# A change to a kernel

A Trainium2 kernel in Tile. Each change is traced through the code before it is run; then its result is given, and at the end why.

## The inputs

From the reference program:

~~~python
D_MODEL = 1024
BATCH = 1
SEQ = 256
DEPTH = 1
D_A = D_MODEL
K_A = 3
D_B = D_MODEL
K_B = 31
N_MEM = 256
N_HEADS = 4
HEAD_DIM = D_MODEL // N_HEADS
D_ATT = N_HEADS * HEAD_DIM
N_BRANCH = 3
D_FF = 2816
K_F = 3
EPS = 1e-6
IN_SPLITS = (3 * D_A, 3 * D_A + 2 * D_B, 3 * D_A + 2 * D_B + D_ATT)
D_IN = 3 * D_A + 2 * D_B + D_ATT + N_BRANCH * D_MODEL
DEPTH_2 = 2
GRID_W = 64
HEAD_DIM_2 = 64
Q_BLOCK = 128
ROPE_THETA = 10000.0
A_HEADS = 8
A_KV_HEADS = 2
B_HEADS = 8
B_Q_RANK = 384
B_KV_RANK = 256
B_NOPE = 64
B_ROPE = 32
B_V = 64
C_HEADS = 16
C_WIN_ROWS = 8
C_WIN_COLS = 16
D_FF_2 = 4 * D_MODEL
A_Q = A_HEADS * HEAD_DIM_2
A_KV = A_KV_HEADS * HEAD_DIM_2
EVEN_SPLITS = (A_Q, A_Q + A_KV, A_Q + 2 * A_KV, A_Q + 2 * A_KV + B_Q_RANK,
               A_Q + 2 * A_KV + B_Q_RANK + B_KV_RANK)
EVEN_IN = A_Q + 2 * A_KV + B_Q_RANK + B_KV_RANK + B_ROPE
MIX_WIDTH = A_HEADS * HEAD_DIM_2 + B_HEADS * B_V
C_WIDTH = C_HEADS * HEAD_DIM_2
N_EVEN = (DEPTH_2 + 1) // 2
def setup_inputs(seed=0):
    out = dict(first_inputs(seed))
    for name, value in second_inputs(seed + 1).items():
        if name != "x":
            out[name + "_2"] = value
    return out
def setup_inputs(seed=0):
    import zlib
    import numpy as np
    out = dict(_drawn_inputs(seed))
    spreads = {}
    factors = {'norm_mem_g': 8.0,
     'b_gate': 8.0,
     'conv_b_bias': 3.004,
     'ln_b_g': 6.469,
     'ln_b_b': 6.22,
     'norm_ffn_g': 3.825,
     'norm_mix_2': 3.0,
     'ev_a_q_norm_2': 8.0,
     'ev_a_k_norm_2': 8.0,
     'ev_b_q_norm_2': 8.0,
     'ev_b_kv_norm_2': 8.0,
     'od_rpb_2': 5.035}
    for name, (base, spread) in spreads.items():
        noise = np.random.default_rng([zlib.crc32(name.encode()), seed]).standard_normal(out[name].shape)
        drawn = base * np.exp(spread * noise) if base else spread * noise
        out[name] = __import__('jax').numpy.asarray(drawn.astype(out[name].dtype))
    for name, factor in factors.items():
        out[name] = (out[name] * factor).astype(out[name].dtype)
    return out
~~~

## The kernel

This version passes the check below. Parts that the changes do not touch are left out, as marked.

~~~python
from contextlib import ExitStack
import concourse.bass as bass
import concourse.tile as tile
from concourse import mybir
from concourse._compat import with_exitstack
F32 = mybir.dt.float32
F32R = mybir.dt.float32r
AF = mybir.ActivationFunctionType
ALU = mybir.AluOpType
AX = mybir.AxisListType
PSUM = bass.MemoryType.PSUM
EPS = 1e-6
LOOK = 3
RAW = 4
UNIT = 2048
SLACK = 0.0
BURST = 3
HYB = 3
LAG = 2
EARLY = ((16, 0, 0), (17, 0, 1), (18, 1, 0), (19, 1, 1))
PIECES = {0: 4, 1: 4, 2: 2, 3: 2}
VEC_PARTS = [
    ("norm_mem_g", 8), ("norm_mix_g", 8), ("conv_b_w", 248), ("conv_b_bias", 8), ("conv_a_w", 24),
    ("b_gate", 24), ("ln_b_g", 8), ("ln_b_b", 8), ("norm_ffn_g", 8), ("conv_ffn_w", 132),
    ("norm_final_g", 8), ("norm_mix_2", 16), ("ev_b_q_norm_2", 3), ("ev_b_kv_norm_2", 2), ("norm_ffn_2", 16),
]
VEC_AT = {}
# ... lines 28 to 31 left out
NVEC = _n
# ... lines 33 to 48 left out
        for cb in range(2):
# ... lines 50 to 59 left out
        for cb in range(2):
# ... lines 61 to 67 left out
        for cb in range(2):
# ... lines 69 to 71 left out
def ffn_order(l):
    o = [("fup", l, 0), ("fup", l, 1)]
    for u in range(2, 16):
        o += [("fup", l, u), ("fdown", l, (u - 2) % 2, (u - 2) // 2)]
    o += [("fdown", l, 0, 7), ("fdown", l, 1, 7)]
    return o
@with_exitstack
def kernel_body(ctx: ExitStack, tc: tile.TileContext, a: dict, out: bass.AP):
    nc = tc.nc
    pe, act, dve, pool = nc.tensor, nc.scalar, nc.vector, nc.gpsimd
    const = ctx.enter_context(tc.tile_pool(name="const", bufs=1))
    p_raw = ctx.enter_context(tc.tile_pool(name="raw", bufs=RAW))
    p_hi = ctx.enter_context(tc.tile_pool(name="hi", bufs=LOOK + 1))
    p_lo = ctx.enter_context(tc.tile_pool(name="lo", bufs=LOOK + 1))
    p_big = ctx.enter_context(tc.tile_pool(name="big", bufs=9))
    p_scr = ctx.enter_context(tc.tile_pool(name="scr", bufs=10))
    p_sm = ctx.enter_context(tc.tile_pool(name="sm", bufs=8))
    p_ps = ctx.enter_context(tc.tile_pool(name="ps", bufs=8, space=PSUM))
    ctx.enter_context(tc.manual_schedule())
    def big(shape=(128, 8, 256), dt=F32):
        return p_big.tile(list(shape), dt, tag="big", name="big")
    def scr(shape=(128, 2, 256), dt=F32):
        return p_scr.tile(list(shape), dt, tag="scr", name="scr")
    def small(n, name="sm"):
        return p_sm.tile([128, n], F32, tag="sm", name=name)
    def ps(shape=(128, 2, 256)):
        return p_ps.tile(list(shape), F32, tag="ps", name="ps")
    def unit_src(key):
        k = key[0]
        if k in ("kvk", "win", "wa", "wb", "wc", "up", "uq", "odqk"):
            return a[k][key[1]]
        if k in ("kvv", "wo", "down", "evin", "evout", "odv", "odout"):
            return a[k][key[1], key[2]]
        if k == "evin2":
            return a[k][key[1]]
        if k in ("down5", "ukv"):
            return a[k]
        if k == "fup":
            return a["fup"][key[1], key[2]]
        return a["fdown"][key[1], key[2], key[3]]
    order = unit_order()
    st = {"i": 0, "load": 0, "split": 0}
    raws, parts = {}, {}
    def load_to(n):
        while st["load"] < min(n, len(order)):
            i = st["load"]
            src = unit_src(order[i])
            w = src.shape[1]
            t = p_raw.tile([128, UNIT], F32, tag="raw", name="raw")
            np_ = PIECES.get(i, 1) if i else 0
            for q in range(np_):
                nc.sync.dma_start(out=t[:, q * w // np_:(q + 1) * w // np_], in_=src[:, q * w // np_:(q + 1) * w // np_])
            raws[i] = (t, w)
            st["load"] += 1
            if i == 1:
                nc.sync.dma_start(out=X, in_=a["x"].rearrange("(t p) c -> p t c", p=128))
    def split_to(n):
        while st["split"] < min(n, len(order)):
            i = st["split"]
            load_to(i + 1)
            t, w = raws.pop(i)
            hi = p_hi.tile([128, UNIT], F32R, tag="hi", name="hi")
            lo = p_lo.tile([128, UNIT], F32R, tag="lo", name="lo")
            np_ = PIECES.get(i, 1) if i else 0
            for q in range(np_):
                sl = slice(q * w // np_, (q + 1) * w // np_)
                act.copy(hi[:, sl], t[:, sl])
                dve.tensor_sub(lo[:, sl], t[:, sl], hi[:, sl].bitcast(F32))
            parts[i] = (hi[:, :w], lo[:, :w])
            st["split"] += 1
    bg = []
    spent = {"pe": 0.0, "dve": 0.0}
    def background(most=BURST):
        n = 0
        while bg and (n < most and spent["dve"] < spent["pe"] + SLACK or most < 0):
            if next(bg[0], 0) == 0:
                bg.pop(0)
            n += 1
        spent["dve"] = max(spent["dve"], spent["pe"] - 1.0)
    def pump():
        split_to(st["i"] + LOOK)
        load_to(st["i"] + LOOK + RAW)
    later = []
    def flush():
        todo, later[:] = later[:], []
        for f in todo:
            f()
    def take(key, ahead=True):
        i = st["i"]
        assert order[i] == key, (order[i], key)
        if ahead:
            split_to(i + 1 + LOOK)
            load_to(i + 1 + LOOK + RAW)
        else:
            split_to(i + 1)
        st["i"] += 1
        spent["pe"] += 5.25
        spent["dve"] += 2.2
        flush()
        background()
        return parts.pop(i)
    def mm3(out_, sh, sl, mh, ml, first, last):
        pe.matmul(out_, lhsT=sh, rhs=mh, start=first, stop=False)
        pe.matmul(out_, lhsT=sh, rhs=ml, start=False, stop=False)
        pe.matmul(out_, lhsT=sl, rhs=mh, start=False, stop=last)
    def a_mm(out_, w, c, xh, xl, k0, k1, K=8):
        wh, wl = (v.rearrange("p (k c) -> p k c", k=K) for v in w)
        for k in range(k0, k1):
            mm3(out_, wh[:, k, c * 128:(c + 1) * 128], wl[:, k, c * 128:(c + 1) * 128],
                xh[:, k, :], xl[:, k, :], k == 0, k == K - 1)
    def a_unit(key, xh, xl):
        w = take(key)
        p = ps()
        for c in range(2):
            a_mm(p[:, c, :], w, c, xh, xl, 0, 8)
        return p
    def b_mm(out_, w, K, xh, xl, k0, t, first, last, c0=0, cols=None):
        wh, wl = (v.rearrange("p (k c) -> p k c", k=K) for v in w)
        n = wh.shape[2] if cols is None else cols
        for k in range(K):
            mm3(out_, xh[:, k0 + k, t * 128:(t + 1) * 128], xl[:, k0 + k, t * 128:(t + 1) * 128],
                wh[:, k, c0:c0 + n], wl[:, k, c0:c0 + n], first and k == 0, last and k == K - 1)
    ident = const.tile([128, 128], F32, name="ident")
    flip = const.tile([128, 128], F32, name="flip")
    vecs = const.tile([128, NVEC], F32, name="vecs")
    ones = const.tile([128, 128], F32, name="ones")
    nhalf = const.tile([128, 16], F32, name="nhalf")
    X = const.tile([128, 2, 1024], F32, name="X")
    ropeC = const.tile([128, 2, 64], F32, name="ropeC")
    ropeS = const.tile([128, 2, 64], F32, name="ropeS")
    ropeC2 = const.tile([128, 2, 32], F32, name="ropeC2")
    ropeS2 = const.tile([128, 2, 32], F32, name="ropeS2")
    gq = const.tile([128, 64], F32, name="gq")
    gk = const.tile([128, 64], F32, name="gk")
    mask = const.tile([128, 64], F32, name="mask")
    def vec(name, k):
        c = VEC_AT[name] + k
        return vecs[:, c:c + 1]
# ... lines 210 to 223 left out
    def power(out_, in_):
        n = in_.shape[-1]
        pool.tensor_tensor(out_, in_, nhalf[:, :n], op=ALU.pow)
    def split_g(hi, lo, src, g):
        act.activation(hi, src, AF.Copy, scale=g)
        dve.scalar_tensor_tensor(lo, src, g, hi.bitcast(F32), op0=ALU.mult, op1=ALU.subtract)
    def split(hi, lo, src):
        act.copy(hi, src)
        dve.tensor_sub(lo, src, hi.bitcast(F32))
    def transposes(src, chunks, sink, idn=None):
        for g in range(0, len(chunks), 4):
            got = []
            for q in range(g, min(g + 4, len(chunks)), 2):
                p = ps()
                for c, ch in enumerate(chunks[q:q + 2]):
                    for t in range(2):
                        pe.transpose(p[:, c, t * 128:(t + 1) * 128], src(t, ch), ident if idn is None else idn)
                    got.append((c, ch, p[:, c, :]))
            for c, ch, p in sorted(got, key=lambda v: v[0]):
                sink(ch, p)
    def new_xT():
        return big(dt=F32R), big(dt=F32R)
    def t_resid(cb, xh, xl, gcol):
        def sink(ch, p):
            split_g(xh[:, ch, :], xl[:, ch, :], p, gcol(ch))
        transposes(lambda t, ch: X[:, t, ch * 128:(ch + 1) * 128], [cb * 4 + i for i in range(4)], sink)
    def row_scale(r, n=None):
        p = ps((128, 256))
        for t in range(2):
            pe.matmul(p[:, t * 128:(t + 1) * 128], lhsT=r[:, t:t + 1].to_broadcast([128, 128]), rhs=ident, start=True, stop=True)
        return p
    def rms(ssq, dst):
        v = ssq.rearrange("p (t c) -> p t c", t=2)
        pool.tensor_tensor(dst, v[:, :, 0], v[:, :, 1], op=ALU.add)
        pool.tensor_scalar(dst, dst, EPS, None, op0=ALU.add)
        power(dst, dst)
    def token_rms(parts, dst):
        p = ps((128, 2, 2))
        for t in range(2):
            pe.matmul(p[:, t, :], lhsT=parts[:, t * 128:(t + 1) * 128], rhs=ones[:, 0:2], start=True, stop=True)
        dve.tensor_scalar(dst, p[:, :, 0], EPS, None, op0=ALU.add)
        power(dst, dst)
# ... lines 266 to 303 left out
    def sink_x(ch, p):
        split_g(xh[:, ch, :], xl[:, ch, :], p, vec("norm_mix_g", ch))
# ... lines 306 to 311 left out
    act.activation(sq, memT, AF.Square, scale=1.0 / 32)
    sqs = scr((128, 256))
    dve.tensor_reduce(sqs, sq.rearrange("p c t -> p t c"), axis=AX.X, op=ALU.add)
    rm = const.tile([128, 2], F32, name="rm")
    def value_unit(cb, kq):
        w = take(("kvv", cb, kq))
        if kq == 0:
            vps[:] = [ps((128, 512)) for _ in range(2)]
        for t in range(2):
            b_mm(vps[t], w, 4, mh, ml, kq * 4, t, kq == 0, kq == 1)
            if kq:
                act.activation(vM[:, t, cb * 512:(cb + 1) * 512], vps[t], AF.Copy, scale=rm[:, t:t + 1])
# ... lines 324 to 326 left out
    def taps(i):
        ch = (2 * i, 2 * i + 1)
        both = slice(2 * i, 2 * i + 2)
        def w(k, c):
            return vec("conv_b_w", k * 8 + c)
        def product(k):
            t = scr()
            s = 30 - k
            for n, c in enumerate(ch):
                act.activation(t[:, n, s:], ub[:, c, :256 - s], AF.Copy, scale=w(k, c))
            return t
# ... lines 338 to 342 left out
        for k in range(29, -1, -1):
            s = 30 - k
            if k % HYB:
                wait.append((s, product(k)))
                if len(wait) > 1:
                    s0, t = wait.pop(0)
                    dve.tensor_tensor(cv[:, both, s0:], cv[:, both, s0:], t[:, :, s0:], op=ALU.add)
                    spent["dve"] += 0.57
# ... lines 351 to 360 left out
    Rm = const.tile([128, 256], F32, name="Rm")
# ... lines 362 to 378 left out
    for cb in range(2):
# ... lines 380 to 387 left out
        mx = small(2)
        dve.tensor_reduce(mx, s, axis=AX.X, op=ALU.max)
# ... lines 390 to 414 left out
    heads = [cross_head(h) for h in range(4)]
    def cross_step(i):
        for h in range(4):
            if 0 <= i - h < 3:
                next(heads[h])
# ... lines 420 to 431 left out
        pv = a_unit(("win", 8 + i), xh, xl)
        gv = scr()
        dve.tensor_tensor(gv, pv, gc, op=ALU.mult)
        spent["dve"] += 2.2
        ca = scr()
        def first_tap(gv=gv, ca=ca, i=i):
            for c in range(2):
                act.activation(ca[:, c, :], gv[:, c, :], AF.Copy, scale=vec("conv_a_w", 16 + 2 * i + c))
# ... lines 440 to 454 left out
    merged = big()
    def gate(u, j, dst):
        p = a_unit(("win", u + j), xh, xl)
        for c in range(2):
            act.activation(dst[:, c, :], p[:, c, :], AF.Sigmoid, bias=vec("b_gate", (u - 24) * 2 + 2 * j + c))
    def merge(i, p, sg, first=False):
        m = merged[:, 2 * i:2 * i + 2, :]
        if first:
            dve.tensor_tensor(m, p, sg, op=ALU.mult)
            spent["dve"] += 0.6
        else:
            tm = scr()
            dve.tensor_tensor(tm, p, sg, op=ALU.mult)
            dve.tensor_tensor(m, m, tm, op=ALU.add)
            spent["dve"] += 1.2
# ... lines 470 to 485 left out
    act.activation(mu, mean, AF.Copy, scale=1.0 / 1024)
    dve.tensor_tensor(cv, cv, mu.unsqueeze(1).to_broadcast([128, 8, 256]), op=ALU.subtract)
    sq = big()
    act.activation(sq, cv, AF.Square, scale=1.0 / 32)
# ... lines 490 to 504 left out
        dve.tensor_tensor(c2, c2, Rl.unsqueeze(1).to_broadcast([128, 2, 256]), op=ALU.mult)
# ... lines 506 to 521 left out
    def accumulators():
        return {(cb, t): ps((128, 512)) for cb in range(2) for t in range(2)}
    def resid(acc, cb, t, ssq, scale=None, between=None):
        xs = X[:, t, cb * 512:(cb + 1) * 512]
        if scale is None:
            dve.tensor_tensor(xs, acc[cb, t], xs, op=ALU.add)
        else:
            dve.scalar_tensor_tensor(xs, acc[cb, t], scale[:, t:t + 1], xs, op0=ALU.mult, op1=ALU.add)
        if between is not None:
            between()
        jk = scr((128, 512))
        act.activation(jk, xs, AF.Square, scale=1.0 / 32, accum_out=ssq[:, 2 * t + cb:2 * t + cb + 1])
    def last_pair(mm0, mm1, acc, ssq, gcol, scale=None):
        nh, nl = new_xT()
        for t in range(2):
            mm0(t)
            resid(acc, 0, t, ssq, scale)
        mm1(0)
        resid(acc, 1, 0, ssq, scale)
        t_resid(0, nh, nl, gcol)
        mm1(1)
        resid(acc, 1, 1, ssq, scale, pump)
        return nh, nl
    def out_units(name, xh, xl, acc, kq):
        for cb in range(2):
            w = take((name, cb, kq))
            for t in range(2):
                b_mm(acc[cb, t], w, 4, xh, xl, kq * 4, t, kq == 0, False)
    def out_last(name, xh, xl, acc, ssq, gcol, kq=1, **kw):
        w = {}
        def mm(cb):
            def go(t):
                if t == 0:
                    w[cb] = take((name, cb, kq), ahead=cb == 0)
                b_mm(acc[cb, t], w[cb], 4, xh, xl, kq * 4, t, False, True)
            return go
        return last_pair(mm(0), mm(1), acc, ssq, gcol, **kw)
    def first_pair(keys, xh, xl, gcol):
# ... lines 560 to 565 left out
        w.append(take(keys[1], ahead=False))
# ... lines 567 to 573 left out
        return pp
    def first_b(key, outs, xh, xl, gcol):
        w = take(key, ahead=False)
        for t in range(2):
            b_mm(outs[t], w, 4, xh, xl, 0, t, True, False)
            if t == 0:
                t_resid(1, xh, xl, gcol)
                pump()
    acc = accumulators()
# ... lines 583 to 586 left out
    gfin = big((128, 1024))
    nc.sync.dma_start(out=gfin, in_=a["gfin1"].to_broadcast([128, 1024]))
    first = first_pair([("up", 0), ("up", 11)], xh, xl, gcol)
    r1 = small(2)
    rms(ssq, r1)
    pR = row_scale(r1)
# ... lines 593 to 617 left out
    def group(ch):
        g = ch // 8
        if g not in grp:
            grp[g] = new_xT()
        gh, gl = grp[g]
        return gh, gl, ch % 8
    acc = accumulators()
# ... lines 625 to 644 left out
    def mm5(cb):
        return lambda t: b_mm(acc[cb, t], w5, 2, gh, gl, 4, t, False, True, cb * 512, 512)
    gmix = const.tile([128, 8], F32, name="gmix")
# ... lines 648 to 658 left out
    rf = small(2)
    rms(ssq, rf)
    s2 = small(2)
    for t in range(2):
        yg = big((128, 1024))
        dve.tensor_tensor(yg, X[:, t, :], gfin, op=ALU.mult)
        act.activation(yg, yg, AF.Square, scale=1.0 / 32, accum_out=s2[:, t:t + 1])
    rr = small(2)
    pool.tensor_tensor(rr, rf, rf, op=ALU.mult)
    pool.tensor_tensor(s2, s2, rr, op=ALU.mult)
    pool.tensor_scalar(s2, s2, EPS, None, op0=ALU.add)
    power(s2, s2)
    pool.tensor_tensor(s2, s2, rf, op=ALU.mult)
    def z_unit(key, kq, outs):
        w = take(key)
        for t in range(2):
            b_mm(outs[t], w, 4, xh, xl, kq * 4, t, kq == 0, kq == 1)
    z = [big((128, 1440)) for _ in range(2)]
    z_unit(("evin2", 0), 0, zc[1])
    z_unit(("evin", 1, 1), 1, zc[0])
    for t in range(2):
        act.activation(z[t][:, 512:1024], zc[0][t], AF.Copy, scale=s2[:, t:t + 1])
    z_unit(("evin2", 1), 1, zc[1])
    for t in range(2):
        act.activation(z[t][:, 1024:1440], zc[1][t], AF.Copy, scale=s2[:, t:t + 1])
    zq = [ps((128, 512)) for _ in range(2)]
    z_unit(("evin", 0, 0), 0, zq)
    rc = const.tile([128, 2, 2], F32, name="rc")
    for t in range(2):
        jk = scr((128, 512))
        act.activation(jk[:, 0:384], z[t][:, 768:1152], AF.Square, accum_out=rc[:, t, 0:1])
        act.activation(jk[:, 0:256], z[t][:, 1152:1408], AF.Square, accum_out=rc[:, t, 1:2])
    pool.tensor_scalar(rc[:, :, 0], rc[:, :, 0], 1.0 / 384, EPS, op0=ALU.mult, op1=ALU.add)
    pool.tensor_scalar(rc[:, :, 1], rc[:, :, 1], 1.0 / 256, EPS, op0=ALU.mult, op1=ALU.add)
    pool.tensor_tensor(rc, rc, nhalf[:, 0:4].rearrange("p (t c) -> p t c", t=2), op=ALU.pow)
    cT = new_xT()
    def sink_c(ch, p):
        g = vec("ev_b_q_norm_2", ch) if ch < 3 else vec("ev_b_kv_norm_2", ch - 3)
        split_g(cT[0][:, ch, :], cT[1][:, ch, :], p, g)
    transposes(lambda t, ch: z[t][:, 768 + ch * 128:896 + ch * 128], list(range(5)), sink_c)
    tabs = []
    for g in (gq, gk):
        tc_ = const.tile([128, 2, 64], F32, name=f"tc{len(tabs)}")
        ts_ = const.tile([128, 2, 64], F32, name=f"ts{len(tabs)}")
        pool.tensor_tensor(tc_, ropeC, g.unsqueeze(1).to_broadcast([128, 2, 64]), op=ALU.mult)
        g4 = g.rearrange("p (h s i) -> p h s i", h=2, s=2)
        for t in range(2):
            s4 = ropeS[:, t, :].rearrange("p (h s i) -> p h s i", h=2, s=2)
            o4 = ts_[:, t, :].rearrange("p (h s i) -> p h s i", h=2, s=2)
            for s in range(2):
                pool.tensor_tensor(o4[:, :, s, :], s4[:, :, s, :], g4[:, :, 1 - s, :], op=ALU.mult)
        tabs += [tc_, ts_]
    def rotate(dst, src, C, S, heads, d, tmp, tmp2, view=None):
        i = d // 4
        dve.tensor_tensor(tmp, src, C.unsqueeze(1).to_broadcast([128, heads, d]), op=ALU.mult)
        s4, x4, o4 = (v.rearrange(r, b=2, s=2) for v, r in ((S, "p (b s i) -> p b s i"), (src, "p h (b s i) -> p h b s i"), (tmp2, "p h (b s i) -> p h b s i")))
        for b in range(2):
            for s in range(2):
                dve.tensor_tensor(o4[:, :, b, s, :], x4[:, :, b, 1 - s, :], s4[:, b, s, :].unsqueeze(1).to_broadcast([128, heads, i]), op=ALU.mult)
        if view is None:
            dve.tensor_tensor(dst, tmp, tmp2, op=ALU.add)
        else:
            u = view.shape[1]
            t4, u4 = (v.rearrange("p (u b) d -> p u b d", u=u) for v in (tmp, tmp2))
            for n in range(u):
                dve.tensor_tensor(view[:, n], t4[:, n], u4[:, n], op=ALU.add)
    def head_rms(c0, heads, dst):
        for t in range(2):
            sqt = scr((128, heads * 64))
            act.activation(sqt, z[t][:, c0:c0 + heads * 64], AF.Square, scale=0.125)
            dve.tensor_reduce(dst[:, t, :], sqt.rearrange("p (h d) -> p h d", h=heads), axis=AX.X, op=ALU.add)
        pool.tensor_scalar(dst, dst, EPS, None, op0=ALU.add)
        pool.tensor_tensor(dst, dst, nhalf[:, 0:2 * heads].rearrange("p (t h) -> p t h", t=2), op=ALU.pow)
    rk = const.tile([128, 2, 2], F32, name="rk")
    head_rms(512, 2, rk)
    kA, kTA = scr((128, 2, 128)), const.tile([128, 256], F32, name="kTA")
    qB, kB = big((128, 2, 768)), big((128, 2, 768))
    for t in range(2):
        zk = z[t][:, 512:640].rearrange("p (h d) -> p h d", h=2)
        tk, tl = scr((128, 2, 64)), scr((128, 2, 64))
        rotate(tk, zk, tabs[2][:, t, :], tabs[3][:, t, :], 2, 64, tk, tl)
        dve.tensor_tensor(kA[:, t, :].rearrange("p (h d) -> p h d", h=2), tk, rk[:, t, :].unsqueeze(2).to_broadcast([128, 2, 64]), op=ALU.mult)
    for t in range(2):
        ta, tb = scr((128, 1, 32)), scr((128, 1, 32))
        rotate(ta, z[t][:, 1408:1440].unsqueeze(1), ropeC2[:, t, :], ropeS2[:, t, :], 1, 32, ta, tb)
        dve.tensor_copy(kB[:, t, :].rearrange("p (h d) -> p h d", h=8)[:, :, 64:96], ta.to_broadcast([128, 8, 32]))
    z_unit(("evin", 0, 1), 1, zq)
    for t in range(2):
        act.activation(z[t][:, 0:512], zq[t], AF.Copy, scale=s2[:, t:t + 1])
    both = big()
    qTA = both[:, 0:4, :]
    vB = both[:, 4:8, :].rearrange("p a b -> p (a b)").rearrange("p (t c) -> p t c", t=2)
    qA = big((128, 2, 512))
    rq, nq = const.tile([128, 2, 8], F32, name="rq"), const.tile([128, 2, 8], F32, name="nq")
    head_rms(0, 8, rq)
    pool.tensor_scalar(rq, rq, 0.125, None, op0=ALU.mult)
    pool.tensor_scalar(nq, rq, -1.0, None, op0=ALU.mult)
    for t in range(2):
        ta, tb = scr((128, 8, 64)), scr((128, 8, 64))
        zh = z[t][:, 0:512].rearrange("p (h d) -> p h d", h=8)
        qv = qA[:, t, :].rearrange("p (b u d) -> p u b d", b=4, u=2)
        rotate(ta, zh, tabs[0][:, t, :], tabs[1][:, t, :], 8, 64, ta, tb, qv)
    for u in range(2):
        w = take(("uq", u))
        for t in range(2):
            p = ps((128, 384))
            b_mm(p, w, 3, cT[0], cT[1], 0, t, True, True)
            act.activation(qB[:, t, u * 384:(u + 1) * 384], p, AF.Copy, scale=rc[:, t, 0:1])
    pk = ps((128, 256))
    for t in range(2):
        pe.transpose(pk[:, t * 128:(t + 1) * 128], kA[:, t, :], ident)
    act.copy(kTA, pk)
    w = take(("ukv",))
    for cb in range(2):
        for t in range(2):
            p = ps((128, 512))
            b_mm(p, w, 2, cT[0], cT[1], 3, t, True, True, cb * 512, 512)
            pv = p.rearrange("p (h d) -> p h d", h=4)
            act.activation(kB[:, t, :].rearrange("p (h d) -> p h d", h=8)[:, 4 * cb:4 * cb + 4, 0:64], pv[:, :, 0:64], AF.Copy, scale=rc[:, t, 1:2])
            act.activation(vB[:, t, cb * 256:(cb + 1) * 256].rearrange("p (h d) -> p h d", h=4), pv[:, :, 64:128], AF.Copy, scale=rc[:, t, 1:2])
    def sink_q(ch, p):
        act.copy(qTA[:, ch, :], p)
    transposes(lambda t, ch: qA[:, t, ch * 128:(ch + 1) * 128], [0, 1, 2, 3], sink_q)
    class Head:
        def __init__(self, q, k, v, pos, neg, o, slot, sums, bias=None):
            self.a = (q, k, v, pos, neg, o, slot, sums, bias)
        def scores(self):
            q, k, v, pos, neg, o, slot, sums, bias = self.a
            s = ps()
            for t in range(2):
                pe.matmul(s[:, t, :], lhsT=q(t), rhs=k, start=True, stop=True)
            mx = small(2)
            self.p = scr()
            src = s
            if bias is None:
                dve.tensor_reduce(mx, s, axis=AX.X, op=ALU.max)
            else:
                src = scr()
                for t in range(2):
                    dve.tensor_tensor_reduce(out=src[:, t, :], in0=s[:, t, :], in1=bias[:, t, :], scale=1.0, scalar=-3.0e38, op0=ALU.add, op1=ALU.max, accum_out=mx[:, t:t + 1])
            if isinstance(neg, float):
                dve.tensor_scalar(mx, mx, neg, None, op0=ALU.mult)
            else:
                dve.tensor_tensor(mx, mx, neg, op=ALU.mult)
            for t in range(2):
                act.activation(self.p[:, t, :], src[:, t, :], AF.Exp, bias=mx[:, t:t + 1], scale=pos(t), accum_out=sums[:, t, slot:slot + 1])
        def turn(self, copy):
            p = ps()
            for t in range(2):
                for m in range(2):
                    pe.transpose(p[:, m, t * 128:(t + 1) * 128], self.p[:, t, m * 128:(m + 1) * 128], ident)
            self.pt = scr()
            copy(self.pt, p)
        def values(self):
            q, k, v, pos, neg, o, slot, sums, bias = self.a
            for t in range(2):
                for m in range(2):
                    pe.matmul(o[:, t, slot, :], lhsT=self.pt[:, m, t * 128:(t + 1) * 128], rhs=v(m), start=m == 0, stop=m == 1)
    groups = {}
    def head_group(g):
        if g not in groups:
            groups[g] = (ps((128, 2, 4, 64)), p_sm.tile([128, 2, 4], F32, tag="sm", name="sums"))
        return groups[g]
    def attention(n, make, fill, oT, idn=None):
        heads, ready = {}, []
        def turn_out():
            if ready:
                g, mf = ready.pop(0)
                def sink(ch, p):
                    split(oT[0][:, 2 * g + ch, :], oT[1][:, 2 * g + ch, :], p)
                transposes(lambda t, ch: mf[:, t, ch * 128:(ch + 1) * 128], [0, 1], sink, idn)
        for i in range(n + 2 * LAG):
            if i < n:
                heads[i] = make(i)
                heads[i].scores()
            if 0 <= i - LAG < n:
                heads[i - LAG].turn(act.copy if i % 3 == 0 else dve.tensor_copy)
            turn_out()
            j = i - 2 * LAG
            if 0 <= j < n:
                heads[j].values()
                if j % 4 == 3:
                    o, sums = groups.pop(j // 4)
                    dve.reciprocal(sums, sums)
                    m = scr((128, 2, 4, 64))
                    dve.tensor_tensor(m, o, sums.unsqueeze(3).to_broadcast([128, 2, 4, 64]), op=ALU.mult)
                    ready.append((j // 4, m.rearrange("p t h d -> p t (h d)")))
            fill(i)
        turn_out()
    oT = new_xT()
    qTB, kTB = big(), big()
    def make_e(h):
        o, sums = head_group(h // 4)
        if h < 8:
            b = 64 * (h // 4)
            return Head(lambda t: qTA[b:b + 64, h % 4, t * 128:(t + 1) * 128], kTA[b:b + 64, :],
                        lambda m: z[m][:, 640 + b:704 + b], lambda t: rq[:, t, h:h + 1], nq[:, :, h], o, h % 4, sums)
        h -= 8
        return Head(lambda t: qTB[0:96, h, t * 128:(t + 1) * 128], kTB[0:96, h, :],
                    lambda m: vB[:, m, h * 64:(h + 1) * 64], lambda t: 96 ** -0.5, -(96 ** -0.5), o, h % 4, sums)
    acc = {}
    def fill_e(i):
        if i == 0:
            for t in range(2):
                qv = qB[:, t, :].rearrange("p (h d) -> p h d", h=8)[:, :, 64:96]
                ta, tb = scr((128, 8, 32)), scr((128, 8, 32))
                rotate(qv, qv, ropeC2[:, t, :], ropeS2[:, t, :], 8, 32, ta, tb)
        if i in (2, 3, 4, 5):
            hp = i - 2
            for src, dst in ((kB, kTB), (qB, qTB)):
                p = ps()
                for c in range(2):
                    for t in range(2):
                        pe.transpose(p[0:96, c, t * 128:(t + 1) * 128], src[:, t, (2 * hp + c) * 96:(2 * hp + c + 1) * 96], ident)
                if src is kB:
                    act.copy(dst[0:96, 2 * hp:2 * hp + 2, :], p[0:96])
                else:
                    dve.tensor_copy(dst[0:96, 2 * hp:2 * hp + 2, :], p[0:96])
        if i in (6, 7):
            t = i - 6
            dve.scalar_tensor_tensor(X[:, t, :], X[:, t, :], rf[:, t:t + 1], gfin, op0=ALU.mult, op1=ALU.mult)
        early(i, "evout", oT)
    def early(i, name, oT):
        for step, cb, t in EARLY:
            if i == step:
                if t == 0:
                    for n in range(2):
                        acc[cb, n] = ps((128, 512))
                    acc["w"] = take((name, cb, 0))
                b_mm(acc[cb, t], acc["w"], 4, oT[0], oT[1], 0, t, True, False)
    attention(16, make_e, fill_e, oT)
    ssq = small(4)
    gcol = lambda ch: vec("norm_ffn_2", ch)
    xh, xl = out_last("evout", oT[0], oT[1], acc, ssq, gcol)
    def relu_ffn(l, xh, xl, ssq, gcol, next_ssq, next_gcol, side):
        first = first_pair([("fup", l, 0), ("fup", l, 1)], xh, xl, gcol)
        r = small(2)
        v = ssq.rearrange("p (t c) -> p t c", t=2)
        pool.tensor_tensor(r, v[:, :, 0], v[:, :, 1], op=ALU.add)
        pool.tensor_scalar(r, r, EPS, None, op0=ALU.add)
        power(r, r)
        r2 = const.tile([128, 2], F32, name=f"r2_{l}")
        pool.tensor_tensor(r2, r, r, op=ALU.mult)
        grp = {}
        def group(ch):
            if ch // 8 not in grp:
                grp[ch // 8] = new_xT()
            gh, gl = grp[ch // 8]
            return gh, gl, ch % 8
        def post(u, p):
            s = scr()
            gh, gl, o = group(2 * u)
            if isinstance(p, list):
                for c in range(2):
                    act.activation(s[:, c, :], p[c], AF.Relu)
            else:
                act.activation(s, p, AF.Relu)
            dve.tensor_tensor(s, s, s, op=ALU.mult)
            split(gh[:, o:o + 2, :], gl[:, o:o + 2, :], s)
        post(0, first[0])
        post(1, first[1])
        acc = accumulators()
        for u in range(2, 16):
# ... lines 922 to 930 left out
        def mm(cb):
            def go(t):
                if t == 0:
                    w[cb] = take(("fdown", l, cb, 7), ahead=cb == 0)
                b_mm(acc[cb, t], w[cb], 4, gh, gl, o, t, False, True)
            return go
        if next_gcol is not None:
            return last_pair(mm(0), mm(1), acc, next_ssq, next_gcol, scale=r2)
        for t in range(2):
# ... lines 940 to 945 left out
    ssq2 = small(4)
    gcol2 = lambda ch: vec("norm_mix_2", 8 + ch)
    xh, xl = relu_ffn(0, xh, xl, ssq, gcol, ssq2, gcol2, lambda u: None)
    ssq, gcol = ssq2, gcol2
    gfin = big((128, 1024))
    nc.sync.dma_start(out=gfin, in_=a["gfin2"].to_broadcast([128, 1024]))
    bias = {}
    def load_bias(h):
        b = scr()
        for t in range(2):
            for r in range(2):
                src = bass.AP(a["rpb"].tensor, (h * 15 + 6 - 2 * t + r) * 127, [[1, 64], [127, 4], [1, 64]])
                nc.sync.dma_start(out=b[64 * r:64 * r + 64, t, :].rearrange("p (r c) -> p r c", r=4), in_=src)
        for t in range(2):
            b3 = b[:, t, :].rearrange("p (r c) -> p r c", r=4)
            pool.tensor_tensor(b3, b3, mask.unsqueeze(1).to_broadcast([128, 4, 64]), op=ALU.add)
        bias[h] = b
    vO = big((128, 2, 1024))
    vp = [ps((128, 512)) for _ in range(2)]
    first_b(("odv", 0, 0), vp, xh, xl, gcol)
    rn = small(2)
    rms(ssq, rn)
    load_bias(0)
    load_bias(1)
    def v_half(cb, kq, t, w):
        b_mm(vp[t], w, 4, xh, xl, kq * 4, t, kq == 0, kq == 1)
        if kq:
            act.activation(vO[:, t, cb * 512:(cb + 1) * 512], vp[t], AF.Copy, scale=rn[:, t:t + 1])
    w = take(("odv", 0, 1))
    for t in range(2):
        v_half(0, 1, t, w)
    pR = row_scale(rn)
    Rk, Rq = R1, const.tile([128, 256], F32, name="Rq")
    act.copy(Rk, pR)
    act.activation(Rq, pR, AF.Copy, scale=0.125)
    qO, kO = big(), big()
    def qk_half(n, c, w):
        p = ps((128, 256))
        a_mm(p, w, c, xh, xl, 0, 8)
        if n >= 4:
            dve.tensor_tensor(kO[:, 2 * (n - 4) + c, :], p, Rk, op=ALU.mult)
            return
        for t in range(2):
            sl = slice(t * 128, (t + 1) * 128)
            dve.tensor_tensor(qO[:, 2 * n + c, sl][:, ::-1], p[:, sl], Rq[:, sl], op=ALU.mult)
    for n in (0, 4, 1, 5):
        w = take(("odqk", n))
        for c in range(2):
            qk_half(n, c, w)
    oT = new_xT()
    acc = {}
    halves = [(("odqk", n), c) for n in (2, 6, 3, 7) for c in range(2)] + [(("odv", 1, kq), t) for kq in range(2) for t in range(2)]
    def make_o(h):
        if h + 2 < 16:
            load_bias(h + 2)
        o, sums = head_group(h // 4)
        b = 64 * (h % 2)
        return Head(lambda t: qO[b:b + 64, h // 2, t * 128:(t + 1) * 128], kO[b:b + 64, h // 2, :],
                    lambda m: vO[:, m, h * 64:(h + 1) * 64], lambda t: 1.0, -1.0, o, h % 4, sums, bias.pop(h))
    def fill_o(i):
        if i < len(halves):
            key, n = halves[i]
            if n == 0:
                acc["w"] = take(key)
                if key[0] == "odv" and key[2] == 0:
                    vp[:] = [ps((128, 512)) for _ in range(2)]
            if key[0] == "odv":
                v_half(1, key[2], n, acc["w"])
            else:
                qk_half(key[1], n, acc["w"])
        early(i, "odout", oT)
    attention(16, make_o, fill_o, oT, flip)
    ssq = small(4)
    gcol = lambda ch: vec("norm_ffn_2", 8 + ch)
    xh, xl = out_last("odout", oT[0], oT[1], acc, ssq, gcol)
    ssq2 = small(4)
    def finish(u):
        t = u - 16
# ... lines 1024 to 1026 left out
        rl = small(1)
        pool.tensor_tensor(rl, ssq2[:, 2 * t:2 * t + 1], ssq2[:, 2 * t + 1:2 * t + 2], op=ALU.add)
        pool.tensor_scalar(rl, rl, EPS, None, op0=ALU.add)
        power(rl, rl)
        dve.tensor_tensor(xa, xa, gfin[:, 0:512], op=ALU.mult)
        act.activation(xa, xa, AF.Copy, scale=rl)
        dve.scalar_tensor_tensor(xb, xb, rl, gfin[:, 512:1024], op0=ALU.mult, op1=ALU.mult)
        rows = out[t * 128:(t + 1) * 128, :]
        nc.sync.dma_start(out=rows[:, 0:512], in_=xa)
        nc.sync.dma_start(out=rows[:, 512:1024], in_=xb)
    relu_ffn(1, xh, xl, ssq, gcol, ssq2, None, finish)
def _layout(inputs):
    import numpy as np
    g = {k: np.asarray(v) for k, v in inputs.items()}
    d = {}
    def pack_a(w, n=256):
        K, C = w.shape
        return w.reshape(K // 128, 128, C // n, n).transpose(2, 1, 0, 3).reshape(C // n, 128, K // 128 * n)
    def pack_b(w, n=512, kq=4):
        K, C = w.shape
        return w.reshape(K // (128 * kq), kq, 128, C // n, n).transpose(3, 0, 2, 1, 4).reshape(C // n, K // (128 * kq), 128, kq * n)
    def rows(w):
        return w.reshape(-1, 128).T
# ... lines 1050 to 1062 left out
    d["evin2"] = pack_b(ev[:, 1024:], 416)[0]
    d["uq"] = pack_a(g["ev_b_w_uq_2"][0], 384)
    d["ukv"] = pack_a(g["ev_b_w_ukv_2"][0], 1024)[0]
    d["evout"] = pack_b(g["ev_w_out_2"][0])
    d["odqk"] = pack_a(g["od_w_qkv_2"][0][:, :2048])
    d["odv"] = pack_b(g["od_w_qkv_2"][0][:, 2048:])
    d["odout"] = pack_b(g["od_w_out_2"][0])
    d["fup"] = np.stack([pack_a(w) for w in g["ffn_w_up_2"]])
    d["fdown"] = np.stack([pack_b(w) for w in g["ffn_w_down_2"]])
    d["gfin1"] = g["norm_final_g"].reshape(1, 1024)
    d["gfin2"] = g["final_norm_2"].reshape(1, 1024)
    d["gq"] = g["ev_a_q_norm_2"].reshape(1, 64)
    d["gk"] = g["ev_a_k_norm_2"].reshape(1, 64)
    d["rpb"] = np.pad(g["od_rpb_2"][0], ((0, 0), (0, 0), (48, 48)), constant_values=-1e30)
    d["ident"] = np.eye(128, dtype=np.float32)
    d["flip"] = np.eye(128, dtype=np.float32)[::-1]
    t = np.arange(256)
    qc = 63 - np.arange(128) % 64
    cs = np.clip(qc - 8, 0, 48)
    kc = np.arange(64)
    inside = (kc[None, :] >= cs[:, None]) & (kc[None, :] < cs[:, None] + 16)
    d["mask"] = np.where(inside, 0.0, -1e30).astype(np.float32)
    for n, w in (("", 64), ("2", 32)):
        h = w // 2
        inv = (np.float32(10000.0) ** (-np.arange(0, h, 2, dtype=np.float32) / np.float32(h))).astype(np.float32)
        c, s = [], []
        for pos in (t // 64, t % 64):
            ang = pos[:, None].astype(np.float32) * inv[None, :]
            c += [np.cos(ang), np.cos(ang)]
            s += [-np.sin(ang), np.sin(ang)]
        for m, v in (("ropeC", c), ("ropeS", s)):
            d[m + n] = np.concatenate(v, axis=1).astype(np.float32).reshape(2, 128, w).transpose(1, 0, 2)
    return {k: np.ascontiguousarray(v) for k, v in d.items()}
def kernel(**inputs):
    import concourse.bacc as _bacc
    import concourse.tile as _tile
    from concourse import mybir as _mybir
    from concourse.bass_utils import run_bass_kernel_spmd as _run
    nc = _bacc.Bacc("TRN2", target_bir_lowering=False, num_devices=1)
    arrays, args = {}, {}
    for name, v in _layout(inputs).items():
        arrays[f"in_{name}_dram"] = v
        args[name] = nc.dram_tensor(f"in_{name}_dram", v.shape, _mybir.dt.from_np(v.dtype), kind="ExternalInput").ap()
    out = nc.dram_tensor("out_0_dram", (256, 1024), F32, kind="ExternalOutput").ap()
# ... lines 1107 to 1111 left out
~~~

## The check

Each version is built for the chip and then run in the instruction-level simulator with its race detector on. The run must end, and the outputs must be finite and agree with the reference within bounds. A version can fail by a data race, a semaphore race, a deadlock, NaN or inf, wrong values, a read of memory that it has not written, or a refusal by the build. The simulator fills memory that was never written with NaN and refuses most reads of bytes that still belong to an earlier tile. Tile gives a tile its slot at its first write; tiles of one tag take their slots in the order in which the code first writes them, while other ready work may be reordered; a deadlock over slots is found when the kernel is built. The race detector takes semaphore waits and drains, with what follows from them, as order. Queue order serves between TensorE's matmuls and transposes, except in the row-tile case below; on another engine it does not order a compute instruction's write after an earlier compute instruction's read, whatever the distance. It also counts as data races, when nothing orders them, two engines on one PSUM bank and 32-partition quadrant, reads included; two matmuls from different row tiles of one tiling mode into one bank and quadrant; and two Pool instructions in which different Q7 cores both read or both write the same 16 partitions, the cores being counted from each operand's start partition. A wait on an engine's compute instruction covers its earlier compute instructions. Most reads of SBUF or PSUM bytes last written under another tensor's name are refused, padding included.

## Change 1, to the kernel above

~~~diff
--- before.py
+++ after.py
@@ -16,8 +16,15 @@
 SLACK = 0.0
 BURST = 3
 HYB = 3
-LAG = 2
+LT, LV = 2, 2
+ORDER = 'stov'
 EARLY = ((16, 0, 0), (17, 0, 1), (18, 1, 0), (19, 1, 1))
+PART = 2
+E_FIRST = 1
+KB_AT = (1, 1, 2, 3)
+QB_AT = (4, 5, 6, 7)
+ROT_AT = (2, 3)
+RES_AT = (17, 18)
 PIECES = {0: 4, 1: 4, 2: 2, 3: 2}
 VEC_PARTS = [
     ("norm_mem_g", 8), ("norm_mix_g", 8), ("conv_b_w", 248), ("conv_b_bias", 8), ("conv_a_w", 24),
@@ -125,20 +132,53 @@
             st["load"] += 1
             if i == 1:
                 nc.sync.dma_start(out=X, in_=a["x"].rearrange("(t p) c -> p t c", p=128))
+    now = []
+    def open_unit():
+        i = st["split"]
+        load_to(i + 1)
+        t, w = raws.pop(i)
+        hi = p_hi.tile([128, UNIT], F32R, tag="hi", name="hi")
+        lo = p_lo.tile([128, UNIT], F32R, tag="lo", name="lo")
+        now[:] = [t, hi, lo, w, 0, 0]
+    def high(n):
+        t, hi, lo, w, a0, _ = now
+        a1 = min(a0 + n, 8)
+        if a1 > a0:
+            sl = slice(a0 * w // 8, a1 * w // 8)
+            act.copy(hi[:, sl], t[:, sl])
+            now[4] = a1
+    def low(n):
+        t, hi, lo, w, a1, b0 = now
+        b1 = min(b0 + n, a1)
+        if b1 > b0:
+            sl = slice(b0 * w // 8, b1 * w // 8)
+            dve.tensor_sub(lo[:, sl], t[:, sl], hi[:, sl].bitcast(F32))
+            now[5] = b1
+        if b1 == 8:
+            parts[st["split"]] = (hi[:, :w], lo[:, :w])
+            st["split"] += 1
+            now.clear()
     def split_to(n):
         while st["split"] < min(n, len(order)):
+            if not now:
+                open_unit()
             i = st["split"]
-            load_to(i + 1)
-            t, w = raws.pop(i)
-            hi = p_hi.tile([128, UNIT], F32R, tag="hi", name="hi")
-            lo = p_lo.tile([128, UNIT], F32R, tag="lo", name="lo")
-            np_ = PIECES.get(i, 1) if i else 0
-            for q in range(np_):
-                sl = slice(q * w // np_, (q + 1) * w // np_)
-                act.copy(hi[:, sl], t[:, sl])
-                dve.tensor_sub(lo[:, sl], t[:, sl], hi[:, sl].bitcast(F32))
-            parts[i] = (hi[:, :w], lo[:, :w])
-            st["split"] += 1
+            if i == 0:
+                parts[0] = now[1], now[2]
+                st["split"] = 1
+                now.clear()
+                continue
+            while now:
+                high(8 // PIECES.get(i, 1))
+                low(8)
+    def trickle(n=PART):
+        if now:
+            low(n)
+        if not now and st["split"] < min(st["i"] + LOOK, len(order)):
+            open_unit()
+        if now:
+            high(n)
+        load_to(st["split"] + RAW)
     bg = []
     spent = {"pe": 0.0, "dve": 0.0}
     def background(most=BURST):
@@ -691,6 +731,8 @@
     pool.tensor_scalar(rc[:, :, 0], rc[:, :, 0], 1.0 / 384, EPS, op0=ALU.mult, op1=ALU.add)
     pool.tensor_scalar(rc[:, :, 1], rc[:, :, 1], 1.0 / 256, EPS, op0=ALU.mult, op1=ALU.add)
     pool.tensor_tensor(rc, rc, nhalf[:, 0:4].rearrange("p (t c) -> p t c", t=2), op=ALU.pow)
+    rq2 = const.tile([128, 2], F32, name="rq2")
+    pool.tensor_scalar(rq2, rc[:, :, 0], -(96 ** -0.5), None, op0=ALU.mult)
     cT = new_xT()
     def sink_c(ch, p):
         g = vec("ev_b_q_norm_2", ch) if ch < 3 else vec("ev_b_kv_norm_2", ch - 3)
@@ -759,26 +801,28 @@
         qv = qA[:, t, :].rearrange("p (b u d) -> p u b d", b=4, u=2)
         rotate(ta, zh, tabs[0][:, t, :], tabs[1][:, t, :], 8, 64, ta, tb, qv)
     for u in range(2):
-        w = take(("uq", u))
+        w = take(("uq", u), ahead=u == 0)
         for t in range(2):
             p = ps((128, 384))
             b_mm(p, w, 3, cT[0], cT[1], 0, t, True, True)
-            act.activation(qB[:, t, u * 384:(u + 1) * 384], p, AF.Copy, scale=rc[:, t, 0:1])
+            act.activation(qB[:, t, u * 384:(u + 1) * 384], p, AF.Copy, scale=rq2[:, t:t + 1])
     pk = ps((128, 256))
     for t in range(2):
         pe.transpose(pk[:, t * 128:(t + 1) * 128], kA[:, t, :], ident)
     act.copy(kTA, pk)
-    w = take(("ukv",))
-    for cb in range(2):
-        for t in range(2):
-            p = ps((128, 512))
-            b_mm(p, w, 2, cT[0], cT[1], 3, t, True, True, cb * 512, 512)
-            pv = p.rearrange("p (h d) -> p h d", h=4)
-            act.activation(kB[:, t, :].rearrange("p (h d) -> p h d", h=8)[:, 4 * cb:4 * cb + 4, 0:64], pv[:, :, 0:64], AF.Copy, scale=rc[:, t, 1:2])
-            act.activation(vB[:, t, cb * 256:(cb + 1) * 256].rearrange("p (h d) -> p h d", h=4), pv[:, :, 64:128], AF.Copy, scale=rc[:, t, 1:2])
+    w = take(("ukv",), ahead=False)
+    def ukv(cb, t):
+        p = ps((128, 512))
+        b_mm(p, w, 2, cT[0], cT[1], 3, t, True, True, cb * 512, 512)
+        pv = p.rearrange("p (h d) -> p h d", h=4)
+        act.activation(kB[:, t, :].rearrange("p (h d) -> p h d", h=8)[:, 4 * cb:4 * cb + 4, 0:64], pv[:, :, 0:64], AF.Copy, scale=rc[:, t, 1:2])
+        act.activation(vB[:, t, cb * 256:(cb + 1) * 256].rearrange("p (h d) -> p h d", h=4), pv[:, :, 64:128], AF.Copy, scale=rc[:, t, 1:2])
+    ukv(0, 0)
+    ukv(0, 1)
     def sink_q(ch, p):
         act.copy(qTA[:, ch, :], p)
     transposes(lambda t, ch: qA[:, t, ch * 128:(ch + 1) * 128], [0, 1, 2, 3], sink_q)
+    ukv(1, 0)
     class Head:
         def __init__(self, q, k, v, pos, neg, o, slot, sums, bias=None):
             self.a = (q, k, v, pos, neg, o, slot, sums, bias)
@@ -790,15 +834,14 @@
             mx = small(2)
             self.p = scr()
             src = s
-            if bias is None:
-                dve.tensor_reduce(mx, s, axis=AX.X, op=ALU.max)
-            else:
+            if bias is not None:
                 src = scr()
                 for t in range(2):
-                    dve.tensor_tensor_reduce(out=src[:, t, :], in0=s[:, t, :], in1=bias[:, t, :], scale=1.0, scalar=-3.0e38, op0=ALU.add, op1=ALU.max, accum_out=mx[:, t:t + 1])
-            if isinstance(neg, float):
-                dve.tensor_scalar(mx, mx, neg, None, op0=ALU.mult)
+                    dve.tensor_tensor_reduce(out=src[:, t, :], in0=s[:, t, :], in1=bias[:, t, :], scale=1.0, scalar=3.0e38, op0=ALU.add, op1=ALU.min, accum_out=mx[:, t:t + 1])
+            elif neg is None:
+                dve.tensor_reduce(mx, s, axis=AX.X, op=ALU.min)
             else:
+                dve.tensor_reduce(mx, s, axis=AX.X, op=ALU.max)
                 dve.tensor_tensor(mx, mx, neg, op=ALU.mult)
             for t in range(2):
                 act.activation(self.p[:, t, :], src[:, t, :], AF.Exp, bias=mx[:, t:t + 1], scale=pos(t), accum_out=sums[:, t, slot:slot + 1])
@@ -819,7 +862,7 @@
         if g not in groups:
             groups[g] = (ps((128, 2, 4, 64)), p_sm.tile([128, 2, 4], F32, tag="sm", name="sums"))
         return groups[g]
-    def attention(n, make, fill, oT, idn=None):
+    def attention(n, make, fill, oT, first, idn=None):
         heads, ready = {}, []
         def turn_out():
             if ready:
@@ -827,14 +870,15 @@
                 def sink(ch, p):
                     split(oT[0][:, 2 * g + ch, :], oT[1][:, 2 * g + ch, :], p)
                 transposes(lambda t, ch: mf[:, t, ch * 128:(ch + 1) * 128], [0, 1], sink, idn)
-        for i in range(n + 2 * LAG):
+        def scores(i):
             if i < n:
                 heads[i] = make(i)
                 heads[i].scores()
-            if 0 <= i - LAG < n:
-                heads[i - LAG].turn(act.copy if i % 3 == 0 else dve.tensor_copy)
-            turn_out()
-            j = i - 2 * LAG
+        def turn(i):
+            if 0 <= i - LT < n:
+                heads[i - LT].turn(act.copy if i % 3 == 0 else dve.tensor_copy)
+        def values(i):
+            j = i - LT - LV
             if 0 <= j < n:
                 heads[j].values()
                 if j % 4 == 3:
@@ -843,7 +887,12 @@
                     m = scr((128, 2, 4, 64))
                     dve.tensor_tensor(m, o, sums.unsqueeze(3).to_broadcast([128, 2, 4, 64]), op=ALU.mult)
                     ready.append((j // 4, m.rearrange("p t h d -> p t (h d)")))
+        for i in range(n + LT + LV):
+            for c in ORDER:
+                {"s": scores, "t": turn, "o": lambda i: turn_out(), "v": values}[c](i)
             fill(i)
+            if first <= i:
+                trickle()
         turn_out()
     oT = new_xT()
     qTB, kTB = big(), big()
@@ -855,28 +904,33 @@
                         lambda m: z[m][:, 640 + b:704 + b], lambda t: rq[:, t, h:h + 1], nq[:, :, h], o, h % 4, sums)
         h -= 8
         return Head(lambda t: qTB[0:96, h, t * 128:(t + 1) * 128], kTB[0:96, h, :],
-                    lambda m: vB[:, m, h * 64:(h + 1) * 64], lambda t: 96 ** -0.5, -(96 ** -0.5), o, h % 4, sums)
+                    lambda m: vB[:, m, h * 64:(h + 1) * 64], lambda t: -1.0, None, o, h % 4, sums)
     acc = {}
+    def turn_b(src, dst, hp):
+        p = ps()
+        for c in range(2):
+            for t in range(2):
+                pe.transpose(p[0:96, c, t * 128:(t + 1) * 128], src[:, t, (2 * hp + c) * 96:(2 * hp + c + 1) * 96], ident)
+        if src is kB:
+            act.copy(dst[0:96, 2 * hp:2 * hp + 2, :], p[0:96])
+        else:
+            dve.tensor_copy(dst[0:96, 2 * hp:2 * hp + 2, :], p[0:96])
     def fill_e(i):
         if i == 0:
-            for t in range(2):
+            ukv(1, 1)
+        for t in range(2):
+            if ROT_AT[t] == i:
                 qv = qB[:, t, :].rearrange("p (h d) -> p h d", h=8)[:, :, 64:96]
                 ta, tb = scr((128, 8, 32)), scr((128, 8, 32))
                 rotate(qv, qv, ropeC2[:, t, :], ropeS2[:, t, :], 8, 32, ta, tb)
-        if i in (2, 3, 4, 5):
-            hp = i - 2
-            for src, dst in ((kB, kTB), (qB, qTB)):
-                p = ps()
-                for c in range(2):
-                    for t in range(2):
-                        pe.transpose(p[0:96, c, t * 128:(t + 1) * 128], src[:, t, (2 * hp + c) * 96:(2 * hp + c + 1) * 96], ident)
-                if src is kB:
-                    act.copy(dst[0:96, 2 * hp:2 * hp + 2, :], p[0:96])
-                else:
-                    dve.tensor_copy(dst[0:96, 2 * hp:2 * hp + 2, :], p[0:96])
-        if i in (6, 7):
-            t = i - 6
-            dve.scalar_tensor_tensor(X[:, t, :], X[:, t, :], rf[:, t:t + 1], gfin, op0=ALU.mult, op1=ALU.mult)
+        for hp in range(4):
+            if KB_AT[hp] == i:
+                turn_b(kB, kTB, hp)
+            if QB_AT[hp] == i:
+                turn_b(qB, qTB, hp)
+        for t in range(2):
+            if RES_AT[t] == i:
+                dve.scalar_tensor_tensor(X[:, t, :], X[:, t, :], rf[:, t:t + 1], gfin, op0=ALU.mult, op1=ALU.mult)
         early(i, "evout", oT)
     def early(i, name, oT):
         for step, cb, t in EARLY:
@@ -886,7 +940,7 @@
                         acc[cb, n] = ps((128, 512))
                     acc["w"] = take((name, cb, 0))
                 b_mm(acc[cb, t], acc["w"], 4, oT[0], oT[1], 0, t, True, False)
-    attention(16, make_e, fill_e, oT)
+    attention(16, make_e, fill_e, oT, E_FIRST)
     ssq = small(4)
     gcol = lambda ch: vec("norm_ffn_2", ch)
     xh, xl = out_last("evout", oT[0], oT[1], acc, ssq, gcol)
@@ -958,7 +1012,7 @@
                 nc.sync.dma_start(out=b[64 * r:64 * r + 64, t, :].rearrange("p (r c) -> p r c", r=4), in_=src)
         for t in range(2):
             b3 = b[:, t, :].rearrange("p (r c) -> p r c", r=4)
-            pool.tensor_tensor(b3, b3, mask.unsqueeze(1).to_broadcast([128, 4, 64]), op=ALU.add)
+            pool.tensor_tensor(b3, mask.unsqueeze(1).to_broadcast([128, 4, 64]), b3, op=ALU.subtract)
         bias[h] = b
     vO = big((128, 2, 1024))
     vp = [ps((128, 512)) for _ in range(2)]
@@ -977,7 +1031,7 @@
     pR = row_scale(rn)
     Rk, Rq = R1, const.tile([128, 256], F32, name="Rq")
     act.copy(Rk, pR)
-    act.activation(Rq, pR, AF.Copy, scale=0.125)
+    act.activation(Rq, pR, AF.Copy, scale=-0.125)
     qO, kO = big(), big()
     def qk_half(n, c, w):
         p = ps((128, 256))
@@ -1001,7 +1055,7 @@
         o, sums = head_group(h // 4)
         b = 64 * (h % 2)
         return Head(lambda t: qO[b:b + 64, h // 2, t * 128:(t + 1) * 128], kO[b:b + 64, h // 2, :],
-                    lambda m: vO[:, m, h * 64:(h + 1) * 64], lambda t: 1.0, -1.0, o, h % 4, sums, bias.pop(h))
+                    lambda m: vO[:, m, h * 64:(h + 1) * 64], lambda t: -1.0, None, o, h % 4, sums, bias.pop(h))
     def fill_o(i):
         if i < len(halves):
             key, n = halves[i]
@@ -1014,7 +1068,7 @@
             else:
                 qk_half(key[1], n, acc["w"])
         early(i, "odout", oT)
-    attention(16, make_o, fill_o, oT, flip)
+    attention(16, make_o, fill_o, oT, 99, flip)
     ssq = small(4)
     gcol = lambda ch: vec("norm_ffn_2", 8 + ch)
     xh, xl = out_last("odout", oT[0], oT[1], acc, ssq, gcol)
@@ -1081,7 +1135,7 @@
     cs = np.clip(qc - 8, 0, 48)
     kc = np.arange(64)
     inside = (kc[None, :] >= cs[:, None]) & (kc[None, :] < cs[:, None] + 16)
-    d["mask"] = np.where(inside, 0.0, -1e30).astype(np.float32)
+    d["mask"] = np.where(inside, 0.0, 1e30).astype(np.float32)
     for n, w in (("", 64), ("2", 32)):
         h = w // 2
         inv = (np.float32(10000.0) ** (-np.arange(0, h, 2, dtype=np.float32) / np.float32(h))).astype(np.float32)
~~~

### Trace

1. The hunks, in order.
 - Constants: `LAG` becomes `LT, LV = 2, 2`. `ORDER`, `PART`, `E_FIRST`, `KB_AT`, `QB_AT`, `ROT_AT`, `RES_AT` are new.
 - Weight splitting: `open_unit`, `high`, `low`, a new `split_to`, and `trickle`. Tags raw, hi, lo.
 - `rq2`, a const [128, 2] tile written by Pool.
 - `uq`: `ahead=u == 0`, scale `rq2`. `ukv`: `ahead=False`, made a function, its last call moved into `fill_e(0)`.
 - `Head.scores`: min form for the bias case and for `neg is None`.
 - `attention`: stages as functions, a `first` argument, `trickle()`.
 - `make_e`, `turn_b`, `fill_e`: signs and new times for the kB/qB transposes, the rotation and the X update.
 - `load_bias` subtracts from the mask; `Rq` has -0.125; `make_o` uses `-1.0, None`; `_layout` mask is +1e30.

2. Split arithmetic. `high(8 // PIECES.get(i, 1))` gives 2 eighths for units 1, which has 4 pieces, and 4 eighths for units 2 and 3: the old slices. For others `high(8)` then `low(8)` covers all. Widths: 2048, 1664 (evin2) and 1152 (uq) all divide by 8. `low` sets `parts` only at `b1 == 8`, and its bound `min(b0 + n, a1)` keeps it within what `high` wrote.

3. Unit 0. Before, `np_` was 0, so no copy was made and `parts[0]` was `hi[:, :w]`. Now it is the whole tile. The two agree if w is 2048; an 8 × 256 "kvk" unit has that width, but `unit_order` and the lines that fill unit 0 are partly left out. The full tile supports `rearrange` as `g.rearrange(...)` on `gq` shows. Nothing printed separates the two forms.

4. Trickle by hand. Let uq0 have index u. Its take calls `split_to(u+4)` and `load_to(u+8)`, so uq0, uq1, ukv and the next unit are split. uq1 and ukv are taken with `ahead=False`: `split_to(u+2)` and `split_to(u+3)` do nothing. Then st["i"] = u+3.
 At i=1 `trickle` sees `split` = u+4 < u+6, opens u+4 and writes eighths 0–1. i=2: low 0–1, high 2–3. i=3 and i=4 likewise reach high 8. i=5: low 6–7 finishes it, u+5 opens, high 0–1. At i=9 u+5 finishes and `split` = u+6 stops further opening. At i=16 the evout take does `split_to(u+7)` for u+6.

5. Are hi/lo slots free in time? There are `LOOK + 1` = 4. Unit u+4 replaces uq0, u+5 replaces uq1, u+6 replaces ukv. Their last matmuls are emitted before the attention loop for uq0 and uq1, and in `fill_e(0)` for ukv, while u+6 is opened at i=16. So every slot awaited is released by work earlier in the code.

6. Raw slots: `load_to(st["split"] + RAW)` allows indices split … split+3, four tiles. The open unit is popped from `raws` but is index `split`, so it is counted. The fourth load waits only for `low` of split-1, which is already emitted. No cycle follows. A half-open unit at a take is finished by `while now:` in `split_to`.

7. Could the late `ukv(1, 1)` read another `w` or a lost tile? The closure binds `w` of `tile_two_blocks_kernel`; the next assignment there is `w = take(("odv", 0, 1))`, after the even attention. `cT` is likewise not rebound. Its tiles stay live to i=0, so big tiles are counted next.

8. Big slots (9). Ahead of attention, up to the transposes of qA: gfin, z0, z1, cT0, cT1, qB, kB, both, qA = 9. No new big is first written until `kTB` at i=1; by then qA (transposed in `sink_q`) and cT (after `ukv(1, 1)`) are done, so kTB makes 7. qTB at i=4 makes 8; kB had its last read at i=3. qB's last read is at i=7. At i=8 `turn_out` writes oT0 and oT1: gfin, z0, z1, both, qTB, kTB, oT0, oT1 = 8. The X update moved to 17 and 18 keeps gfin longer, but z is last read at i=11 and qTB, kTB at i=15. The new xT pair in `last_pair` therefore finds room.

9. `rf` also lives longer, in the sm tag of 8. Beside it are at most two `sums` and the mx tiles that scores release each iteration. That fits. X itself: `RES_AT` 17 and 18 come before `resid` in `out_last`, and no printed line touches X between.

10. scr (10 slots), even loop at a late point: three `p`, three `pt`, one `m` make 7 at the turn. The rotation's ta and tb come after turn and values, when two `p` and two or three `pt` remain. PSUM (8): order `stov` with j = i-4 is the old order. `ukv` takes one bank and leaves at once; each `turn_b` takes one. At i=18 there are the four accumulators, one `o` and no scores.

11. Are transposed bytes ready? `KB_AT` starts at i=1; kB columns 0:64 for both cb and t are written by i=0, and columns 64:96 by the earlier `tensor_copy`. qB is rotated at 2 and 3, transposed at 4 to 7. Head 8 is made at i=8 and reads pair 0 (i=4); head 15 reads pair 3 (i=7). vB is read from i=12. `turn_b` tests `src is kB` on the same object. Rows 96:128 of qTB/kTB are unread because operands take `[0:96`.

12. Signs, B heads: q is scaled by -(96^-0.5)·rc, and the rotation is linear, so s = -score. mx = min(s) = -max(score). Exp of `-1.0`·s + mx is exp(score - max). The Trainium skill's ScalarE page gives `func(scale * in + bias)`, which is this form. A heads keep `nq` and max, since their `neg` is not None.

13. Signs, odd heads: `Rq` gives q·(-0.125); b3 = mask - rpb, so src = -(qk + rpb) inside, and +1e30 or 2e30 outside. The padding -1e30 becomes +1e30, no overflow. The reduction starts from 3.0e38 with min, above 2e30, so min is the window's true one. Outside, exp(-1e30 + mx) is 0. The flip in qO is independent of sign. Is the mask tile used elsewhere in the left-out lines? Only its load is needed; the printed use is the one changed.

14. Operands: the Pool instructions on `rq2` and b3 use SBUF only. `in1` and output of b3 coincide element for element, on the same cores' partitions. `rq2` is written from `rc` after the pow and read per partition as [128, 1] by ScalarE, legal. VectorE min reduces one PSUM source with an SBUF bias, within the one-PSUM-input rule of the PSUM page. `rq2` adds a few bytes of SBUF.

15. Leftover names: no printed line still uses `LAG`. `now`, `high`, `low` and `trickle` do not clash with printed names. In `attention` with 99, i reaches only 19, so the odd loop never trickles.

16. Weighing: no fault stands. The riskiest new access is the piecewise hi/lo writing in `trickle`, into slots of uq0, uq1; it is closed by `st["split"] < min(st["i"] + LOOK, len(order))` and by `parts` being set only at `b1 == 8`. Second is `ukv(1, 1)` in `fill_e(0)`, closed by `KB_AT` starting at 1. Remaining doubt lies in left-out lines around unit 0. The forecast is a pass.

Verdict before the run: it passes the check (chance of passing: 88 in 100).

### Result

The version passed the check.

## Why change 1 passed

A near version deadlocked:

~~~text
DeadlockException: Deadlock detected!
Tile raw_8993 (needed by I-8994, InstDMACopy from kernel.py::127) is waiting for a slot of tag 'raw' (without tag= or offset=, a tile's tag is its name) of pool 'raw' (bufs=4); all of that tag's slots are held by raw_8709, raw_8769, raw_8827, raw_8887.
If the tiles on a line above must be live at the same time, raise bufs= for their tag or give some of them another tag.
  line 1147, in kernel: with _tile.TileContext(nc) as tc:
~~~

From that version to this one (the hunks that bear on the fault; 12 others are left out):

~~~diff
--- before.py
+++ after.py
@@ -17,10 +17,13 @@
 BURST = 3
 HYB = 3
-LAG = 2
+LT, LV = 2, 2
+ORDER = 'stov'
 EARLY = ((16, 0, 0), (17, 0, 1), (18, 1, 0), (19, 1, 1))
 PART = 2
-E_FIRST, E_STEPS = 3, 1
-O_FIRST, O_STEPS = 0, 2
-O_AHEAD = False
+E_FIRST = 1
+KB_AT = (1, 1, 2, 3)
+QB_AT = (4, 5, 6, 7)
+ROT_AT = (2, 3)
+RES_AT = (17, 18)
 PIECES = {0: 4, 1: 4, 2: 2, 3: 2}
 VEC_PARTS = [
@@ -176,5 +179,5 @@
         if now:
             high(n)
-            load_to(st["i"] + LOOK + RAW)
+        load_to(st["split"] + RAW)
     bg = []
     spent = {"pe": 0.0, "dve": 0.0}
@@ -881,8 +888,10 @@
                     dve.tensor_tensor(m, o, sums.unsqueeze(3).to_broadcast([128, 2, 4, 64]), op=ALU.mult)
                     ready.append((j // 4, m.rearrange("p t h d -> p t (h d)")))
+        for i in range(n + LT + LV):
+            for c in ORDER:
+                {"s": scores, "t": turn, "o": lambda i: turn_out(), "v": values}[c](i)
             fill(i)
             if first <= i:
-                for _ in range(steps):
-                    trickle()
+                trickle()
         turn_out()
     oT = new_xT()
@@ -1042,10 +1056,10 @@
         b = 64 * (h % 2)
         return Head(lambda t: qO[b:b + 64, h // 2, t * 128:(t + 1) * 128], kO[b:b + 64, h // 2, :],
-                    lambda m: vO[:, m, h * 64:(h + 1) * 64], lambda t: 1.0, -1.0, o, h % 4, sums, bias.pop(h))
+                    lambda m: vO[:, m, h * 64:(h + 1) * 64], lambda t: -1.0, None, o, h % 4, sums, bias.pop(h))
     def fill_o(i):
         if i < len(halves):
             key, n = halves[i]
             if n == 0:
-                acc["w"] = take(key, ahead=O_AHEAD)
+                acc["w"] = take(key)
                 if key[0] == "odv" and key[2] == 0:
                     vp[:] = [ps((128, 512)) for _ in range(2)]
~~~

The easiest thing to break was prefetch during partial splitting. `open_unit` pops a raw tile, but its slot stays held until the last `low` has read it. The passing `trickle` ends with `load_to(st["split"] + RAW)`: the open unit has index `split`, so at most four tiles, split to split+3, are held, matching `RAW = 4`.

The near version called `load_to(st["i"] + LOOK + RAW)` there. With `take(key, ahead=O_AHEAD)` splitting lags, so that bound requests a fifth tile. That is the message: `raw_8993`, wanted by a load DMA, finds all four raw slots held.

The message does not name the loop. The odd loop is likely: the first three holder gaps are 58 or 60 ids, about one `odqk` unit (48 matmuls). There `load_bias` DMAs follow on `nc.sync`, behind the blocked load. A bias tile takes its `scr` slot at that DMA, before later `scr` tiles of the scores, whose instructions precede the releasing `low` on VectorE. That closes a likely cycle; only the slot shortage is stated by the message.

The passing version also sets `first` to 99 in the odd loop, so it never trickles there, and uses plain `take(key)`. The deciding rules come from the code's slot counts and the check's rule on slots. The new bound alone, with the odd loop trickling, is not run.

On a chip. No chip run of this version is shown, and a pass in the simulator leaves that open.

The trace in hindsight. The forecast was right, and step 6 decided it by counting the open unit among the four raw tiles; step 15 adds that the odd loop never trickles.

Step 8 is false at "qTB at i=4 makes 8": kB was last read at i=3, so gfin, z0, z1, qB, both, kTB and qTB make 7. Step 10 is false at "two or three `pt` remain" for the rotations: at i=2 one `pt` exists and at i=3 two. Step 10 also puts four accumulators at i=18, but `acc[1, 1]` is first written at i=19, so three hold banks then. None of these counts threatens its limit.

Step 3 rested partly on left-out lines for unit 0; the pass settles that doubt for the simulator. The hi/lo order of steps 4 and 5 recounts correctly.

To carry over. When a split is spread over several calls, bound prefetch by the unit still being split rather than by the unit last taken, and look for other DMAs that queue behind a load waiting for a slot.
